# A change to a kernel

A Trainium2 kernel in Tile for eight cores. Each change is traced through the code before it is run; then its result is given, and at the end why.

## The inputs

From the reference program:

~~~python
D_MODEL = 1024
BATCH = 1
SEQ = 256
DEPTH = 2
HEAD_DIM = 64
A_HEADS = 8
B_HEADS = 4
C_HEADS = 4
A_WIDTH = A_HEADS * HEAD_DIM
B_WIDTH = B_HEADS * HEAD_DIM
C_WIDTH = C_HEADS * HEAD_DIM
MIX_WIDTH = A_WIDTH + B_WIDTH + C_WIDTH
MOBA_BLOCK = 256
MOBA_TOPK = 3
MOBA_QCHUNK = 128
RET_CHUNK = 256
MLSTM_CHUNK = 128
PAD_MULT = 256
CONV_K = 4
RMS_EPS = 1e-6
HEAD_NORM_EPS = 1e-5
ROPE_BASE = 10000.0
SPLIT_SIZES = [A_WIDTH] * 4 + [B_WIDTH] * 4 + [C_WIDTH] * 5 + [C_HEADS, C_HEADS]
N_IN = sum(SPLIT_SIZES)
kernel_name = "hymba_style_moba_retention_mlstm_trunk"
_drawn_inputs = setup_float32
def setup_float32(seed: int = 0) -> dict:
    key = jax.random.key(0)
    ks = jax.random.split(key, 12)
    f32 = jnp.float32
    x = jax.random.normal(ks[0], (BATCH, SEQ, D_MODEL), f32)
    norm_w = 1.0 + 0.02 * jax.random.normal(ks[1], (DEPTH, D_MODEL), f32)
    w_in = jax.random.normal(ks[2], (DEPTH, D_MODEL, N_IN), f32) * D_MODEL ** -0.5
    conv_w = jax.random.normal(ks[3], (DEPTH, CONV_K, 2 * C_WIDTH), f32) * CONV_K ** -0.5
    conv_b = 0.02 * jax.random.normal(ks[4], (DEPTH, 2 * C_WIDTH), f32)
    i_bias = 0.1 * jax.random.normal(ks[5], (DEPTH, C_HEADS), f32)
    f_bias = jnp.linspace(3.0, 6.0, C_HEADS, dtype=f32)[None, :] + 0.1 * jax.random.normal(ks[6], (DEPTH, C_HEADS), f32)
    gate_bias = jnp.concatenate([i_bias, f_bias], axis=-1)
    ret_norm_w = 1.0 + 0.02 * jax.random.normal(ks[7], (DEPTH, B_WIDTH), f32)
    mlstm_norm_w = 1.0 + 0.02 * jax.random.normal(ks[8], (DEPTH, C_WIDTH), f32)
    w_out = jax.random.normal(ks[9], (DEPTH, MIX_WIDTH, D_MODEL), f32) * MIX_WIDTH ** -0.5
    final_norm_w = 1.0 + 0.02 * jax.random.normal(ks[10], (D_MODEL,), f32)
    return {"x": x, "norm_w": norm_w, "w_in": w_in, "conv_w": conv_w, "conv_b": conv_b,
            "gate_bias": gate_bias, "ret_norm_w": ret_norm_w, "mlstm_norm_w": mlstm_norm_w,
            "w_out": w_out, "final_norm_w": final_norm_w}
def setup_float32(seed=0):
    import zlib
    import numpy as np
    out = dict(_drawn_inputs(seed))
    spreads = {}
    factors = {'conv_b': 5.166, 'ret_norm_w': 5.813, 'mlstm_norm_w': 7.318, 'final_norm_w': 2.912}
    for name, (base, spread) in spreads.items():
        noise = np.random.default_rng([zlib.crc32(name.encode()), seed]).standard_normal(out[name].shape)
        drawn = base * np.exp(spread * noise) if base else spread * noise
        out[name] = __import__('jax').numpy.asarray(drawn.astype(out[name].dtype))
    for name, factor in factors.items():
        out[name] = (out[name] * factor).astype(out[name].dtype)
    return out
def setup_inputs():
    return {k: jnp.asarray(v).astype(jnp.bfloat16) for k, v in setup_float32(0).items()}
~~~

## The kernel

This version passes the check below.

~~~python
import math
import numpy as np
import concourse.bass as bass
from concourse import mybir
BF = mybir.dt.bfloat16
F32 = mybir.dt.float32
ALU = mybir.AluOpType
ACTF = mybir.ActivationFunctionType
AX = mybir.AxisListType
GROUPS = [list(range(8))]
NEG = -1.0e30
def input_shard_spec():
    eight = ("core_a", "core_b", "hbm")
    return {"w_out": (None, None, eight), "final_norm_w": (eight,)}
def _tables():
    cb = np.zeros((8, 128, 512), np.float32)
    fl = np.zeros((8, 128, 12), np.float32)
    theta = 1.0 / (10000.0 ** np.linspace(0.0, 1.0, 32))
    ang = np.arange(256)[None, :] * theta[:, None]
    cos, sin = np.cos(ang), np.sin(ang)
    cos64 = np.concatenate([cos, cos], 0)
    sin64 = np.concatenate([sin, -sin], 0)
    for r in range(8):
        slope = 2.0 ** (-(r + 1))
        fl[r, 64, 8:12] = (-slope, 0.0, 0.0, 1.0)
        fl[r, 65, 8:12] = (0.0, 1.0, slope, 0.0)
        if r < 4:
            cb[r, :, 0:256] = np.concatenate([cos64, cos64], 0)
            cb[r, :, 256:512] = np.concatenate([sin64, sin64], 0)
            fl[r, :, 1] = 1.0
            fl[r, :, 3] = 20.0
            fl[r, :, 7] = math.log(2.0 ** (5.0 + r) - 1.0)
        else:
            fl[r, :, 0] = 1.0
            fl[r, :, 2] = 0.5
            fl[r, :, 5] = 2.0
    return cb, fl
def kernel(tc, ins, outs):
    import ml_dtypes
    nc = tc.nc
    x, w_in, w_out = ins["x"], ins["w_in"], ins["w_out"]
    out = outs[0]
    V, S, G, T = nc.vector, nc.scalar, nc.gpsimd, nc.tensor
    cb_np, fl_np = _tables()
    cb_d = nc.inline_tensor(cb_np.astype(ml_dtypes.bfloat16), name="cb_tab")
    fl_d = nc.inline_tensor(fl_np, name="fl_tab")
    ENG = mybir.EngineType
    with (
        tc.sbuf_pool(name="const", bufs=1) as cp,
        tc.sbuf_pool(name="work", bufs=2) as wp,
        tc.psum_pool(name="psum", bufs=1) as pp,
        tc.manual_schedule(engines={ENG.PE, ENG.DVE, ENG.Activation, ENG.SP}),
    ):
        def bank(i, dt=F32):
            return pp.tile([128, 512 if dt == F32 else 1024], dt, name=f"bank{i}", tag=f"bank{i}")
        xs = [cp.tile([128, 1024], BF, name=f"xs{b}") for b in range(2)]
        nrow = cp.tile([16, 128], BF, name="nrow")
        crow = cp.tile([16, 128], BF, name="crow")
        fl = cp.tile([128, 12], F32, name="fl")
        gb8 = cp.tile([128, 2, 8], BF, name="gb8")
        fw = cp.tile([128, 128], BF, name="fw")
        cb = cp.tile([128, 512], BF, name="cb")
        xown = cp.tile([128, 2, 128], BF, name="xown")
        Wt = [cp.tile([128, 8, 584], BF, name=f"w{l}") for l in range(2)]
        Wo = [cp.tile([128, 8, 128], BF, name=f"wo{l}") for l in range(2)]
        wv = [w_in[l].rearrange("(k p) n -> p k n", p=128) for l in range(2)]
        wgr = [cp.tile([128, 8, 8], BF, name=f"wgr{l}") for l in range(2)]
        crowf = cp.tile([16, 512], BF, name="crowf")
        onesf = cp.tile([128, 128], F32, name="onesf")
        V.memset(onesf[:], 1.0)
        zrow = cp.tile([128, 256], F32, name="zrow")
        V.memset(zrow[:], 0.0)
        onesb = cp.tile([128, 256], BF, name="onesb")
        V.memset(onesb[:], 1.0)
        hrow = cp.tile([4, 256], BF, name="hrow")
        V.memset(crow[:], 0.0)
        identf = cp.tile([128, 128], F32, name="identf")
        G.affine_select(out=identf[:], in_=onesf[:], pattern=[[1, 128]], compare_op=ALU.is_equal, fill=0.0, base=0, channel_multiplier=-1)
        tri = cp.tile([128, 128], BF, name="tri")
        G.affine_select(out=tri[:], in_=onesb[:, 0:128], pattern=[[1, 128]], compare_op=ALU.is_ge, fill=0.0, base=0, channel_multiplier=-1)
        ntri = cp.tile([128, 128], BF, name="ntri")
        G.tensor_scalar(out=ntri[:], in0=tri[:], scalar1=-1.0, scalar2=1.0, op0=ALU.mult, op1=ALU.mult)
        nones = cp.tile([128, 128], BF, name="nones")
        V.memset(nones[:], -1.0)
        cmask = cp.tile([128, 128], BF, name="cmask")
        G.affine_select(out=cmask[:], in_=zrow[:, 0:128], pattern=[[-1, 128]], compare_op=ALU.is_ge, fill=NEG, base=0, channel_multiplier=1)
        iot = cp.tile([128, 256], F32, name="iot")
        G.iota(iot[64:66, :], pattern=[[1, 256]], base=0, channel_multiplier=0, allow_small_or_imprecise_dtypes=True)
        qkx = [cp.tile([66, 256], BF, name=f"qkx{h}") for h in range(2)]
        maskE = cp.tile([128, 128], F32, name="maskE")
        G.affine_select(out=maskE[:], in_=zrow[:, 0:128], pattern=[[1, 128]], compare_op=ALU.is_ge, fill=1.0e30, base=0, channel_multiplier=-1)
        def piece(l, c0, off, n=64):
            nc.sync.dma_start(out=Wt[l][:, :, c0:c0 + n], in_=wv[l][:, :, off if isinstance(off, slice) else bass.ds(off, n)])
        def load_wo(l):
            for h in range(2):
                nc.sync.dma_start(out=Wo[l][64 * h:64 * h + 64], in_=w_out[l, 512 * h:512 * h + 512, :].rearrange("(r p) n -> p r n", p=64))
        nc.sync.dma_start(out=nrow[:], in_=ins["norm_w"].rearrange("l (k p) -> (l k) p", p=128))
        spid = nc.sync.partition_id()
        S.dma_start(out=xs[0][:], in_=x[0, 0:128, :])
        S.dma_start(out=xs[1][:], in_=x[0, 128:256, :])
        S.preload_act_table_set("natural_log_exp_and_others")
        st = spid // 4
        ubase = nc.sync.snap(spid * 64 + st * 768 + 2048)
        piece(0, 128, ubase)
        nc.sync.dma_start(out=fl[:], in_=fl_d[bass.ds(spid, 1)].rearrange("o p n -> p (o n)"))
        nc.sync.dma_start(out=gb8[:], in_=ins["gate_bias"][:, :].unsqueeze(0).to_broadcast([128, 2, 8]))
        with nc.allow_non_contiguous_dma(reason="gate columns"):
            nc.sync.dma_start(out=wgr[0][:], in_=wv[0][:, :, 4352:4360])
        piece(0, 192, ubase + 256)
        G.dma_start(out=crowf[0:8, :], in_=ins["conv_w"].rearrange("l j c -> (l j) c"))
        G.dma_start(out=crowf[8:10, :], in_=ins["conv_b"][:, :])
        ugate = nc.sync.snap(spid * 64 + st * 1024 + 2816)
        abase = nc.sync.snap(spid * 64)
        vpid = nc.vector.partition_id()
        vc = nc.vector.snap(vpid % 4)
        vc64 = nc.vector.snap((vpid % 4) * 64)
        vn1 = nc.vector.snap(vpid + 8)
        G.dma_start(out=hrow[0:2, :], in_=ins["ret_norm_w"][:, :])
        G.dma_start(out=hrow[2:4, :], in_=ins["mlstm_norm_w"][:, :])
        nc.sync.dma_start(out=cb[:], in_=cb_d[bass.ds(spid, 1)].rearrange("o p n -> p (o n)"))
        piece(0, 0, abase)
        piece(0, 64, abase + 512)
        piece(0, 448, ubase + 512)
        piece(0, 512, ubase + 768)
        piece(0, 384, abase + 1024)
        piece(0, 320, ugate)
        piece(0, 256, abase + 1536)
        load_wo(0)
        nc.sync.dma_start(out=xown[:], in_=x[0].rearrange("(b p) d -> p b d", p=128)[:, :, bass.ds(spid * 128, 128)])
        def warm(n, cols=256):
            wps = bank(7)
            for _ in range(n):
                T.matmul(wps[:, 0:cols], lhsT=onesb[:, 0:128], rhs=onesb[:, 0:cols], start=True, stop=True)
        eps6 = cp.tile([128, 1], F32, name="eps6")
        V.memset(eps6[:], 1e-6)
        eps5 = cp.tile([128, 1], F32, name="eps5")
        V.memset(eps5[:], 1e-5)
        yU = cp.tile([128, 2, 128], F32, name="yU")
        V.memset(yU[:], 0.0)
        pexp = cp.tile([128, 2], F32, name="pexp")
        V.memset(pexp[:], -0.5)
        pbs = [cp.tile([128, 260], BF, name=f"pb{l}") for l in range(2)]
        for l in range(2):
            V.memset(pbs[l][:, 0:4], 0.0)
        vt = [cp.tile([128, 2, 130], BF, name=f"v{l}") for l in range(2)]
        identb = cp.tile([128, 128], BF, name="identb")
        V.tensor_copy(identb[:], identf[:])
        ident = identb[:]
        permb = cp.tile([128, 128], BF, name="permb")
        pv = permb[:].rearrange("p (g h c) -> p g h c", g=2, h=2)
        iv = identf[:].rearrange("p (g h c) -> p g h c", g=2, h=2)
        V.tensor_copy(pv[:, :, 0, :], iv[:, :, 1, :])
        V.tensor_copy(pv[:, :, 1, :], iv[:, :, 0, :])
        perm = permb[:]
        warm(8)
        ncp = bank(6, BF)
        T.transpose(ncp[:, 0:16], nrow[:, :], ident[0:16, 0:16])
        ncol = cp.tile([128, 16], F32, name="ncol")
        V.tensor_copy(ncol[:], ncp[:, 0:16])
        hT0 = cp.tile([128, 8, 256], BF, name="hT0")
        ss0 = cp.tile([128, 2], F32, name="ss0")
        tps = [[(bank(2, BF), 0), (bank(3, BF), 4)], [(bank(4, BF), 0), (bank(5, BF), 4), (bank(1, BF), 6)]]
        for b in range(2):
            junk = wp.tile([128, 1024], BF, name="junk")
            S.activation(junk[:], xs[b][:], ACTF.Square, accum_out=ss0[:, b:b + 1])
        def tp(b, k, n=1):
            p, k0 = [g for g in tps[b] if g[1] <= k][-1]
            return p[:, (k - k0) * 128:(k - k0 + n) * 128]
        def tposes(b):
            for k in range(8):
                T.transpose(tp(b, k), xs[b][:, k * 128:(k + 1) * 128], ident)
        def evac(b, k0, k1):
            V.tensor_tensor(out=hT0[:, k0:k1, b * 128:(b + 1) * 128], in0=tp(b, k0, k1 - k0).rearrange("p (k t) -> p k t", t=128),
                            in1=ncol[:, k0:k1].unsqueeze(2).to_broadcast([128, k1 - k0, 128]), op=ALU.mult)
        def evac_act(b, k):
            S.activation(hT0[:, k, b * 128:(b + 1) * 128], tp(b, k), ACTF.Copy, scale=ncol[:, k:k + 1])
        def wgate(l):
            V.tensor_scalar(out=Wt[l][:, :, 576:578], in0=wgr[l][:].rearrange("p k (a c) -> p k a c", a=2)[:, :, :, bass.ds(vc, 1)].rearrange("p k a c -> p k (a c)"), scalar1=fl[:, 0:1], scalar2=None, op0=ALU.mult)
        def rs_from(dst, src, eps, scale):
            S.activation(dst, src, ACTF.Ln, bias=eps[:], scale=scale)
            S.activation(dst, dst, ACTF.Exp, scale=-0.5)
        gb = cp.tile([128, 2, 2], F32, name="gb")
        dg = cp.tile([128, 2, 5, 128], BF, name="dg")
        ccol = cp.tile([128, 10], F32, name="ccol")
        cols = cp.tile([128, 16], F32, name="cols")
        nw1 = cp.tile([128, 1], F32, name="nw1")
        hwu = cp.tile([128, 2], F32, name="hwu")
        hcol = cp.tile([128, 4], F32, name="hcol")
        hsel = cp.tile([4, 128], BF, name="hsel")
        V.memset(hsel[:, 0:64], 0.0)
        tposes(0)
        evac(0, 0, 4)
        tposes(1)
        evac(0, 4, 8)
        warm(6)
        rc0 = cp.tile([128, 2], F32, name="rc0")
        evac_act(1, 6)
        S.activation(rc0[:], ss0[:], ACTF.Ln, bias=eps6[:], scale=1.0 / 1024.0)
        evac_act(1, 7)
        S.activation(rc0[:], rc0[:], ACTF.Exp, scale=-0.5)
        evac(1, 0, 4)
        wgate(0)
        evac(1, 4, 6)
        RB0 = cp.tile([128, 256], F32, name="RB0")
        tab = cp.tile([128, 2, 256], BF, name="tab")
        ccols = [ccol, cp.tile([128, 10], F32, name="ccol1")]
        def diags(l):
            if l:
                V.tensor_copy(ccols[1][:], ccol[:])
            ccol_ = ccols[l]
            for j in (4, 0, 1, 2):
                c = ccol_[:, 8 + l:9 + l] if j == 4 else ccol_[:, 4 * l + j:4 * l + j + 1]
                G.tensor_scalar(out=dg[:, l, j, :], in0=ident, scalar1=c, scalar2=1.0, op0=ALU.mult, op1=ALU.mult)
        def mktab(l):
            V.tensor_scalar(out=tab[:, l, :], in0=cb[:, 0:256], scalar1=ccol[:, 4 * l + 3:4 * l + 4], scalar2=None, op0=ALU.add)
        def consts_b():
            h2 = wp.tile([128, 2], F32, name="h2")
            G.tensor_scalar(out=hwu[:], in0=hcol[:, 0:2], scalar1=fl[:, 1:2], scalar2=0.5, op0=ALU.mult, op1=ALU.mult)
            G.tensor_scalar(out=h2[:], in0=hcol[:, 2:4], scalar1=fl[:, 0:1], scalar2=0.5, op0=ALU.mult, op1=ALU.mult)
            G.tensor_tensor(out=hwu[:], in0=hwu[:], in1=h2[:], op=ALU.add)
        def make_layer(l, hT, RB, rc):
            w = Wt[l]
            t = {}
            B2 = [128, 2, 64]
            def sb(name, shape, dt=F32):
                t[name] = wp.tile(shape, dt, name=name)
                return t[name]
            def proj(dst, c0, ks=range(8)):
                for k in ks:
                    T.matmul(dst, lhsT=w[:, k, c0:c0 + 128], rhs=hT[:, k, :], start=(k == 0), stop=(k == 7))
            def gates(b):
                t[f"gp{b}"] = bank(3 if b else 0)
                for k in range(8):
                    T.matmul(t[f"gp{b}"][:, 0:2], lhsT=hT[:, k, b * 128:(b + 1) * 128], rhs=w[:, k, 576:578], start=(k == 0), stop=(k == 7))
            def if2(b):
                if b == 0:
                    sb("if2", [128, 2, 2])
                V.scalar_tensor_tensor(out=t["if2"][:, b, :], in0=t[f"gp{b}"][:, 0:2], scalar=rc[:, b:b + 1], in1=gb[:, l, :], op0=ALU.mult, op1=ALU.add)
            def af():
                i = t["if2"]
                af = sb("af", [128, 2])
                V.scalar_tensor_tensor(out=af[:], in0=i[:, :, 1], scalar=-1.0, in1=i[:, :, 1], op0=ALU.mult, op1=ALU.max)
                S.activation(af[:], af[:], ACTF.Exp, scale=-1.0)
                S.activation(af[:], af[:], ACTF.Ln, bias=1.0)
            def set0():
                S.preload_act_table_set("exp_and_others")
            def set6():
                S.preload_act_table_set("natural_log_exp_and_others")
            def ihl():
                h = sb("ih", [128, 2, 2], BF)
                V.tensor_copy(h[:, 0, :], t["if2"][:, :, 0])
                V.tensor_tensor(out=h[:, 1, :], in0=t["if2"][:, :, 0], in1=h[:, 0, :], op=ALU.subtract)
            def lf():
                h, f = sb("lh", [128, 2, 2], BF), sb("lf", [128, 2])
                V.scalar_tensor_tensor(out=h[:, 0, :], in0=t["if2"][:, :, 1], scalar=0.0, in1=t["af"][:], op0=ALU.min, op1=ALU.subtract)
                V.scalar_tensor_tensor(out=f[:], in0=t["if2"][:, :, 1], scalar=0.0, in1=t["af"][:], op0=ALU.min, op1=ALU.subtract)
                V.tensor_tensor(out=h[:, 1, :], in0=f[:], in1=h[:, 0, :], op=ALU.subtract)
            def abi():
                t["ab"] = p = bank(4)
                for b in range(2):
                    for j in range(2):
                        T.matmul(p[:, b * 128:(b + 1) * 128], lhsT=t["ih"][:, j, b:b + 1].to_broadcast([128, 128]), rhs=ident, start=(j == 0 and b == 0), stop=False)
            def abf():
                p, h = t["ab"], t["lh"]
                for j in range(2):
                    last = j == 1
                    T.matmul(p[:, 0:128], lhsT=h[:, j, 0:1].to_broadcast([128, 128]), rhs=ntri[:], start=False, stop=False)
                    T.matmul(p[:, 128:256], lhsT=h[:, j, 0:1].to_broadcast([128, 128]), rhs=nones[:], start=False, stop=False)
                    T.matmul(p[:, 128:256], lhsT=h[:, j, 1:2].to_broadcast([128, 128]), rhs=ntri[:], start=False, stop=last)
            def fp():
                t["fp"] = p = bank(0)
                h = t["lh"]
                for j in range(2):
                    T.matmul(p[:, 0:2], lhsT=tri[:], rhs=h[:, j, :], start=(j == 0), stop=False)
                for j in range(2):
                    T.matmul(p[:, 1:2], lhsT=onesb[:, 0:128], rhs=h[:, j, 0:1], start=False, stop=(j == 1))
            def ac():
                V.tensor_tensor(out=sb("ac", [128, 2])[:], in0=t["if2"][:, :, 0], in1=t["fp"][:, 0:2], op=ALU.subtract)
            def fc():
                V.tensor_scalar(out=sb("fc", [128, 2])[:], in0=t["fp"][:, 0:2], scalar1=-1.0, scalar2=math.log(2.0), op0=ALU.mult, op1=ALU.add)
            def scan():
                V.tensor_tensor_scan(out=sb("mx", [128, 384])[:, 0:256], data0=t["ab"][:, 0:256], data1=zrow[:], initial=0.0, op0=ALU.max, op1=ALU.max)
            def mrow():
                h = sb("mh", [1, 2, 256], BF)
                S.copy(h[:, 0, :], t["mx"][0:1, 0:256])
                G.tensor_tensor(out=h[:, 1, :], in0=t["mx"][0:1, 0:256], in1=h[:, 0, :], op=ALU.subtract)
            def mp():
                t["mp"] = p = bank(7)
                for b in range(2):
                    for j in range(2):
                        T.matmul(p[:, b:b + 1], lhsT=t["mh"][:, j, b * 128:(b + 1) * 128], rhs=onesb[0:1, 0:1], start=(b == 0 and j == 0), stop=(b == 1 and j == 1))
            def masks():
                mx = t["mx"]
                V.tensor_tensor(out=mx[:, 256:384], in0=mx[:, 128:256], in1=maskE[:], op=ALU.add)
                G.tensor_tensor(out=mx[:, 0:128], in0=mx[:, 0:128], in1=maskE[:], op=ALU.add)
            def exps():
                et = sb("et", [128, 384])
                S.activation(et[:, 256:384], t["mx"][:, 256:384], ACTF.Exp, bias=t["ac"][:, 1:2], scale=-1.0)
                S.activation(et[:, 0:256], t["mx"][:, 0:256], ACTF.Exp, bias=t["ac"][:, 0:1], scale=-1.0)
            def flo():
                f = sb("flo", [128, 2])
                for b in range(2):
                    S.activation(f[:, b:b + 1], t["mp"][:, b:b + 1], ACTF.Exp, scale=-1.0, bias=t["fc"][:, b:b + 1])
            def pu(ks):
                if 0 in ks:
                    t["pu"] = bank(1)
                proj(t["pu"][:, 0:256], 128, ks)
            def pb():
                V.tensor_tensor(out=pbs[l][:, 4:260], in0=t["pu"][:, 0:256], in1=RB[:], op=ALU.mult)
            def upre():
                t["up"] = p = bank(3)
                T.matmul(p[:, 0:256], lhsT=dg[:, l, 4, :], rhs=onesb[:, 0:256], start=True, stop=False)
            def conv():
                p = t["up"]
                for j in range(3):
                    T.matmul(p[:, 0:256], lhsT=dg[:, l, j, :], rhs=pbs[l][:, 1 + j:257 + j], start=False, stop=False)
                T.matmul(p[:, 0:256], lhsT=ident, rhs=t["pc"][:], start=False, stop=False)
                T.matmul(p[:, 0:256], lhsT=perm, rhs=t["psn"][:], start=False, stop=True)
            def eu():
                S.activation(sb("eu", [128, 256])[:], t["up"][:, 0:256], ACTF.Tanh, bias=fl[:, 3:4], scale=fl[:, 2:3])
            def quku():
                V.scalar_tensor_tensor(out=sb("qu", [64, 256], BF)[:], in0=t["eu"][0:64], scalar=1.0, in1=t["up"][0:64, 0:256], op0=ALU.add, op1=ALU.mult)
                V.scalar_tensor_tensor(out=sb("ku", [64, 256], BF)[:], in0=t["eu"][64:128], scalar=1.0, in1=t["up"][64:128, 0:256], op0=ALU.add, op1=ALU.mult)
            def su():
                t["su"] = p = bank(0)
                T.matmul(p[:, 0:256], lhsT=t["ku"][:, 0:128], rhs=t["qu"][:], start=True, stop=True)
                T.matmul(p[:, 256:384], lhsT=t["ku"][:, 128:256], rhs=t["qu"][:, 128:256], start=True, stop=True)
            def pa(ks):
                if 0 in ks:
                    t["pa"] = bank(5)
                proj(t["pa"][:, 0:256], 0, ks)
            def qa():
                t["qa"] = qkx[0]
                V.scalar_tensor_tensor(out=t["qa"][0:64, :], in0=t["pa"][0:64, 0:256], scalar=0.125, in1=RB[0:64, :], op0=ALU.mult, op1=ALU.mult)
            def ka():
                t["ka"] = qkx[1]
                V.tensor_tensor(out=t["ka"][0:64, :], in0=t["pa"][64:128, 0:256], in1=RB[64:128, :], op=ALU.mult)
            def sam():
                t["sa"] = p = bank(1)
                T.matmul(p[:, 0:128], lhsT=ident, rhs=cmask[:], start=True, stop=False)
                T.matmul(p[:, 256:384], lhsT=ident, rhs=cmask[:], start=False, stop=False)
            def sa():
                p, q, k = t["sa"], t["qa"], t["ka"]
                T.matmul(p[:, 0:128], lhsT=q[:, 0:128], rhs=k[:, 0:128], start=False, stop=False)
                for i in range(2):
                    T.matmul(p[:, 128 + 128 * i:256 + 128 * i], lhsT=q[:, 128:256], rhs=k[:, 128 * i:128 * i + 128], start=False, stop=(i == 1))
            def nm():
                n = sb("nm", [128, 2])
                V.tensor_reduce(out=n[:, 0:1], in_=t["sa"][:, 0:128], axis=AX.X, op=ALU.max, negate=True)
                V.tensor_reduce(out=n[:, 1:2], in_=t["sa"][:, 128:384], axis=AX.X, op=ALU.max, negate=True)
            def pm():
                p, s = sb("pm", [128, 384], BF), sb("sm", [128, 2])
                S.activation(p[:, 0:128], t["sa"][:, 0:128], ACTF.Exp, bias=t["nm"][:, 0:1], accum_out=s[:, 0:1])
                S.activation(p[:, 128:384], t["sa"][:, 128:384], ACTF.Exp, bias=t["nm"][:, 1:2], accum_out=s[:, 1:2])
            def ptp():
                t["ptp"] = p = bank(5, BF)
                for i in range(3):
                    T.transpose(p[:, i * 128:(i + 1) * 128], t["pm"][:, i * 128:(i + 1) * 128], ident)
            def pt():
                S.copy(sb("pt", [128, 384], BF)[:], t["ptp"][:, 0:384])
            def tok(b, ks=range(8)):
                if 0 in ks:
                    t[f"tk{b}"] = bank(6 if b else 2)
                for k in ks:
                    T.matmul(t[f"tk{b}"][:, 0:192], lhsT=hT[:, k, b * 128:(b + 1) * 128], rhs=w[:, k, 384:576], start=(k == 0), stop=(k == 7))
            def tok1a():
                tok(1, range(4))
            def tok1b():
                tok(1, range(4, 8))
            def pc():
                V.tensor_tensor(out=sb("pc", [128, 256], BF)[:], in0=pbs[l][:, 4:260], in1=tab[:, l, :], op=ALU.mult)
            def psn():
                (G if l else V).tensor_tensor(out=sb("psn", [128, 256], BF)[:], in0=pbs[l][:, 4:260], in1=cb[:, 256:512], op=ALU.mult)
            def vv(b):
                S.activation(vt[l][:, b, 0:128], t[f"tk{b}"][:, 0:128], ACTF.Copy, scale=rc[:, b:b + 1])
            def vvv(b):
                V.tensor_scalar(out=vt[l][:, b, 0:128], in0=t[f"tk{b}"][:, 0:128], scalar1=rc[:, b:b + 1], scalar2=None, op0=ALU.mult)
            def arc():
                G.tensor_scalar(out=sb("arc", [128, 2])[:], in0=rc[:], scalar1=fl[:, 2:3], scalar2=1.0, op0=ALU.mult, op1=ALU.mult)
                G.tensor_scalar(out=sb("hrc", [128, 2])[:], in0=rc[:], scalar1=0.5, scalar2=1.0, op0=ALU.mult, op1=ALU.mult)
            def eo(b):
                if b == 0:
                    sb("eo", [128, 2, 64])
                S.activation(t["eo"][:, b, :], t[f"tk{b}"][:, 128:192], ACTF.Tanh, bias=fl[:, 3:4], scale=t["arc"][:, b:b + 1])
            def wm():
                V.scalar_tensor_tensor(out=sb("wm", [128, 384], BF)[:], in0=t["su"][:, 0:384], scalar=0.03125, in1=t["et"][:], op0=ALU.mult, op1=ALU.mult)
            def ou():
                t["ou"] = p = bank(4)
                m, v = t["wm"], vt[l]
                T.matmul(p[:, 0:65], lhsT=m[:, 0:128], rhs=v[:, 0, 64:129], start=True, stop=True)
                T.matmul(p[:, 66:131], lhsT=m[:, 128:256], rhs=v[:, 0, 64:129], start=True, stop=False)
                T.matmul(p[:, 66:131], lhsT=m[:, 256:384], rhs=v[:, 1, 64:129], start=False, stop=True)
            def hh1():
                ouv = t["ou"][:, 0:132].rearrange("p (b c) -> p b c", b=2)
                dd, d1 = sb("dd", [128, 2]), sb("d1", [128, 2])
                V.tensor_tensor(out=d1[:], in0=ouv[:, :, 64], in1=t["flo"][:], op=ALU.max)
                h = sb("hh", B2)
                V.scalar_tensor_tensor(out=h[:], in0=t["eo"][:], scalar=1.0, in1=ouv[:, :, 0:64], op0=ALU.add, op1=ALU.mult)
                V.scalar_tensor_tensor(out=dd[:], in0=ouv[:, :, 64], scalar=-1.0, in1=d1[:], op0=ALU.mult, op1=ALU.max)
                G.tensor_tensor(out=dd[:], in0=dd[:], in1=dd[:], op=ALU.mult)
            def hh2():
                h = t["hh"]
                bs, mv, q4 = sb("bs", [128, 2, 6]), sb("mv", [128, 2, 2]), sb("q4", [128, 2])
                for b in range(2):
                    V.bn_stats(out=bs[:, b, :], in_=h[:, b, :])
                for b in range(2):
                    V.bn_aggr(out=mv[:, b, :], in_=bs[:, b, :])
                V.scalar_tensor_tensor(out=q4[:], in0=t["dd"][:], scalar=1e-5, in1=mv[:, :, 1], op0=ALU.mult, op1=ALU.add)
                rq = sb("rq", [128, 2])
                G.tensor_tensor(out=rq[:], in0=q4[:], in1=pexp[:], op=ALU.pow)
                G.tensor_tensor(out=rq[:], in0=rq[:], in1=rc[:], op=ALU.mult)
            def rqa():
                V.reciprocal(t["sm"][:], t["sm"][:])
                V.tensor_tensor(out=sb("rqa", [128, 2])[:], in0=rc[:], in1=t["sm"][:], op=ALU.mult)
            def oa():
                t["oa"] = p = bank(0)
                q, v = t["pt"], vt[l]
                T.matmul(p[:, 0:64], lhsT=q[:, 0:128], rhs=v[:, 0, 0:64], start=True, stop=True)
                T.matmul(p[:, 64:128], lhsT=q[:, 128:256], rhs=v[:, 0, 0:64], start=True, stop=False)
                T.matmul(p[:, 64:128], lhsT=q[:, 256:384], rhs=v[:, 1, 0:64], start=False, stop=True)
            def gg(b):
                t[f"gg{b}"] = p = bank(3 if b else 2)
                for k in range(8):
                    T.matmul(p[:, 0:128], lhsT=hT[:, k, b * 128:(b + 1) * 128], rhs=w[:, k, 256:384], start=(k == 0), stop=(k == 7))
            def eg(b):
                if b == 0:
                    sb("eg", [128, 2, 128])
                S.activation(t["eg"][:, b, :], t[f"gg{b}"][:, 0:128], ACTF.Tanh, scale=t["hrc"][:, b:b + 1])
            def sg(b):
                if b == 0:
                    sb("sg", [128, 2, 128])
                V.scalar_tensor_tensor(out=t["sg"][:, b, :], in0=t["eg"][:, b, :], scalar=1.0, in1=t[f"gg{b}"][:, 0:128], op0=ALU.add, op1=ALU.mult)
            def ya():
                y = sb("yA", B2, BF)
                for b in range(2):
                    V.scalar_tensor_tensor(out=y[:, b, :], in0=t["oa"][:, 64 * b:64 * b + 64], scalar=t["rqa"][:, b:b + 1], in1=t["sg"][:, b, 0:64], op0=ALU.mult, op1=ALU.mult)
            def yt():
                u = sb("yt", B2)
                for b in range(2):
                    V.scalar_tensor_tensor(out=u[:, b, :], in0=t["hh"][:, b, :], scalar=t["mv"][:, b, 0:1], in1=t["sg"][:, b, 64:128], op0=ALU.subtract, op1=ALU.mult)
            def yu():
                V.tensor_tensor(out=yU[:, :, 64:128], in0=t["yt"][:], in1=t["rq"][:].unsqueeze(2).to_broadcast(B2), op=ALU.mult)
            def yma():
                yp = bank(1, BF)
                for b in range(2):
                    T.transpose(yp[0:64, b * 128:(b + 1) * 128], t["yA"][:, b, :], ident)
                S.activation(yma_[l][:], yp[0:64, 0:256], ACTF.Copy, scale=0.5)
            def ymu():
                yp = [bank(5), bank(6)]
                for b in range(2):
                    T.transpose(yp[b][:, 0:128], yU[:, b, :], identf[:])
                S.activation(ymu_[l][0][64:128, :], yp[0][64:128, 0:128], ACTF.Copy, scale=hwu[64:128, l:l + 1])
                V.tensor_scalar(out=ymu_[l][1][64:128, :], in0=yp[1][64:128, 0:128], scalar1=hwu[64:128, l:l + 1], scalar2=None, op0=ALU.mult)
            env = dict(locals())
            env["warm"] = warm
            return lambda names: [env[n.split(":")[0]](*([eval(n.split(":")[1])] if ":" in n else [])) for n in names.split()] and t
        yma_ = [cp.tile([64, 256], BF, name=f"yma{l}") for l in range(2)]
        ymu_ = [[cp.tile([128, 128], BF, name=f"ymu{l}{b}") for b in range(2)] for l in range(2)]
        yas = [cp.tile([128, 8, 256], BF, name=f"yas{l}") for l in range(2)]
        def split_gather(l):
            def run():
                y = yas[l]
                dst = [y[0:64], y[64:128, :, 0:128], y[64:128, :, 128:256]]
                src = [yma_[l][:], ymu_[l][0][64:128, :], ymu_[l][1][64:128, :]]
                with tc.collective(replica_groups=GROUPS, shared_outs=dst, sems=3) as cc:
                    incs = [cc.remote_dma_broadcast_einops(dst[i], src[i], remote_sem=cc.sems[i], repeat="R p f -> S p R f") for i in range(3)]
                    for i in range(3):
                        cc.wait_inc(cc.sems[i], incs[i], acquire=[dst[i]])
                return y
            return run
        def gather(dst, src):
            with tc.collective(replica_groups=GROUPS, shared_outs=[dst], sems=1) as cc:
                (recv,) = cc.sems
                inc = cc.remote_dma_broadcast_einops(dst, src, remote_sem=recv, repeat="R p f -> S p R f")
                cc.wait_inc(recv, inc, acquire=[dst])
        def w2_piece(i, held=False):
            if i == 0:
                with nc.allow_non_contiguous_dma(reason="gate columns"):
                    nc.sync.dma_start(out=wgr[1][:], in_=wv[1][:, :, 4352:4360])
                return
            v1 = [(128, ubase), (192, ubase + 256), (448, ubase + 512), (512, ubase + 768), (384, abase + 1024), (0, abase), (64, abase + 512), (320, ugate), (256, abase + 1536)][i - 1]
            if held is not False:
                V.tensor_copy(Wt[1][64:128, 0, v1[0]:v1[0] + 2], held)
            piece(1, *v1)
        for i in range(6):
            w2_piece(i)
        def rc_split(rc, l):
            h = cp.tile([128, 2, 2], BF, name=f"rch{l}")
            def hi():
                V.tensor_copy(h[:, 0, :], rc[:])
            def lo():
                V.tensor_tensor(out=h[:, 1, :], in0=rc[:], in1=h[:, 0, :], op=ALU.subtract)
            return h, hi, lo
        def rb_mm(h):
            rb = bank(6)
            for b in range(2):
                for j in range(2):
                    T.matmul(rb[:, b * 128:(b + 1) * 128], lhsT=h[:, j, b:b + 1].to_broadcast([128, 128]), rhs=ident, start=(j == 0), stop=(j == 1))
            return rb
        rch0, rhi0, rlo0 = rc_split(rc0, 0)
        L = make_layer(0, hT0, RB0, rc0)
        def mkgb(l):
            V.scalar_tensor_tensor(out=gb[:, l, :], in0=gb8[:, l, :].rearrange("p (a c) -> p a c", a=2)[:, :, bass.ds(vc, 1)].rearrange("p a c -> p (a c)"), scalar=fl[:, 0:1], in1=fl[:, 6:8], op0=ALU.mult, op1=ALU.add)
        L("gates:0 gates:1")
        mkgb(0)
        rhi0()
        L("if2:0")
        rlo0()
        L("pu:range(8) if2:1 af")
        rb = rb_mm(rch0)
        V.tensor_copy(crow[0:10, 0:64], crowf[0:10, bass.ds(vc64, 64)])
        V.tensor_copy(crow[0:10, 64:128], crowf[0:10, 256:512][:, bass.ds(vc64, 64)])
        S.copy(RB0[:], rb[:, 0:256])
        L("ihl")
        ccp = bank(2, BF)
        T.transpose(ccp[:, 0:16], crow[:, :], ident[0:16, 0:16])
        L("abi warm:3 lf set0")
        V.tensor_scalar(out=ccol[:], in0=ccp[:, 0:10], scalar1=fl[:, 0:1], scalar2=None, op0=ALU.mult)
        diags(0)
        for h in range(2):
            G.tensor_scalar(out=qkx[h][64:66, :], in0=iot[64:66, :], scalar1=fl[64:66, 8 + 2 * h:9 + 2 * h], scalar2=fl[64:66, 9 + 2 * h:10 + 2 * h], op0=ALU.mult, op1=ALU.add)
        for l in range(2):
            for b in range(2):
                G.tensor_copy(vt[l][:, b, 128:129], fl[:, 5:6])
        L("pb arc abf fp")
        mktab(0)
        L("pc psn scan pa:range(4) upre conv pa:range(4,8) warm:3 ac fc masks")
        L("eu exps mrow quku qa ka su sam sa tok:0 tok:1 wm nm vv:0 eo:0 vvv:1")
        mkgb(1)
        diags(1)
        V.tensor_copy(hsel[:, 64:128], hrow[:, bass.ds(vc64, 64)])
        hcp = bank(7, BF)
        T.transpose(hcp[:, 16:20], hsel[:, :], ident[0:4, 0:4])
        V.tensor_copy(hcol[:], hcp[:, 16:20])
        consts_b()
        L("pm mp flo eo:1")
        V.tensor_copy(nw1[:], ncol[:, bass.ds(vn1, 1)])
        L("gg:0 ou ptp gg:1 hh1 hh2 pt eg:0 eg:1 rqa sg:0 oa sg:1 ya yt warm:6")
        ga = split_gather(0)
        L("yma warm:3 yu ymu set6 warm:9")
        for i in (6, 7):
            w2_piece(i, ymu_[0][1][64:128, 0:2])
        mktab(1)
        wgate(1)
        ya0 = ga()
        x1p = [bank(0), bank(2)]
        for b in range(2):
            T.matmul(x1p[b][:, 0:128], lhsT=xown[:, b, :], rhs=ident, start=True, stop=False)
        for b in range(2):
            for r in range(8):
                T.matmul(x1p[b][:, 0:128], lhsT=Wo[0][:, r, :], rhs=ya0[:, r, b * 128:(b + 1) * 128], start=False, stop=(r == 7))
        x1n = [cp.tile([128, 128], BF, name=f"x1n{b}") for b in range(2)]
        x1m = cp.tile([128, 256], BF, name="x1m")
        sq = cp.tile([128, 256], BF, name="sq")
        for b in range(2):
            if b:
                V.tensor_scalar(out=x1n[b][:], in0=x1p[b][:, 0:128], scalar1=nw1[:], scalar2=None, op0=ALU.mult)
            else:
                S.activation(x1n[b][:], x1p[b][:, 0:128], ACTF.Copy, scale=nw1[:])
            S.activation(sq[:, b * 128:(b + 1) * 128], x1p[b][:, 0:128], ACTF.Square)
        warm(4)
        sp_ = bank(6)
        for b in range(2):
            T.matmul(sp_[:, b:b + 1], lhsT=sq[:, b * 128:(b + 1) * 128], rhs=onesb[:, 0:1], start=True, stop=True)
        warm(3)
        ssm = cp.tile([128, 2], F32, name="ssm")
        V.tensor_copy(ssm[:], sp_[:, 0:2])
        for b in range(2):
            V.tensor_copy(x1m[:, b * 128:(b + 1) * 128], x1p[b][:, 0:128])
        hT1 = cp.tile([128, 8, 256], BF, name="hT1")
        ssa = cp.tile([128, 8, 2], F32, name="ssa")
        with tc.collective(replica_groups=GROUPS, shared_outs=[hT1[:], ssa[:]], sems=3) as cc:
            incs = []
            for b in range(2):
                incs.append(cc.remote_dma_broadcast_einops(hT1[:, :, b * 128:(b + 1) * 128], x1n[b][:], remote_sem=cc.sems[b], repeat="R p f -> S p R f"))
            inc2 = cc.remote_dma_broadcast_einops(ssa[:], ssm[:], remote_sem=cc.sems[2], repeat="R p f -> S p R f")
            cc.wait_inc(cc.sems[0], incs[0], acquire=[hT1[:, :, 0:128]])
            cc.wait_inc(cc.sems[1], incs[1], acquire=[hT1[:, :, 128:256]])
            cc.wait_inc(cc.sems[2], inc2, acquire=[ssa[:]])
        ss1 = cp.tile([128, 2], F32, name="ss1")
        L = None
        V.tensor_reduce(out=ss1[:], in_=ssa[:].rearrange("p r b -> p b r"), axis=AX.X, op=ALU.add)
        rc1 = cp.tile([128, 2], F32, name="rc1")
        rs_from(rc1[:], ss1[:], eps6, 1.0 / 1024.0)
        RB1 = cp.tile([128, 256], F32, name="RB1")
        rch1, rhi1, rlo1 = rc_split(rc1, 1)
        L = make_layer(1, hT1, RB1, rc1)
        L("gates:0 tok:0 gates:1 pu:range(5)")
        L("if2:0")
        rhi1()
        L("if2:1")
        rlo1()
        L("af")
        rb = rb_mm(rch1)
        L("pu:range(5,8) ihl")
        for i in (8, 9):
            w2_piece(i, hT1[64:128, 0, 128:130])
        V.tensor_copy(Wo[1][0:64, 0, 0:2], hT1[0:64, 0, 128:130])
        load_wo(1)
        nc.sync.dma_start(out=fw[:], in_=ins["final_norm_w"][:].unsqueeze(0).to_broadcast([128, 128]))
        S.copy(RB1[:], rb[:, 0:256])
        L("set0 lf pb abi abf fp arc vv:0 eo:0 pa:range(8) psn scan pc ac fc masks mrow qa ka upre conv eu exps tok:1 sam sa mp quku flo su gg:0 vv:1 eo:1 nm wm warm:2 ou gg:1 pm eg:0 ptp eg:1 hh1 hh2 warm:5 pt rqa oa sg:0 sg:1 ya yt warm:6")
        ga = split_gather(1)
        L("yma warm:4 yu ymu set6 warm:5")
        ya1 = ga()
        op = [bank(0), bank(2)]
        om = [cp.tile([128, 128], BF, name=f"om{b}") for b in range(2)]
        oss = [cp.tile([128, 1], F32, name=f"oss{b}") for b in range(2)]
        oma = [cp.tile([128, 8, 128], BF, name=f"oma{b}") for b in range(2)]
        osa = [cp.tile([128, 8, 1], F32, name=f"osa{b}") for b in range(2)]
        for b in range(2):
            T.matmul(op[b][:, 0:128], lhsT=x1m[:, b * 128:(b + 1) * 128], rhs=ident, start=True, stop=False)
        for b in range(2):
            for r in range(8):
                T.matmul(op[b][:, 0:128], lhsT=ya1[:, r, b * 128:(b + 1) * 128], rhs=Wo[1][:, r, :], start=False, stop=(r == 7))
        junk3 = wp.tile([128, 128], F32, name="junk3")
        for b in range(2):
            S.activation(junk3[:], op[b][:, 0:128], ACTF.Square, accum_out=oss[b][:])
            V.tensor_tensor(out=om[b][:], in0=op[b][:, 0:128], in1=fw[:], op=ALU.mult)
        with tc.collective(replica_groups=GROUPS, shared_outs=[oma[0][:], oma[1][:], osa[0][:], osa[1][:]], sems=4) as cc:
            dsts = (osa[0], oma[0], osa[1], oma[1])
            incs = [cc.remote_dma_broadcast_einops(d[:], m[:], remote_sem=cc.sems[i], repeat="R p f -> S p R f") for i, (d, m) in enumerate(zip(dsts, (oss[0], om[0], oss[1], om[1])))]
            for i, d in enumerate(dsts):
                cc.wait_inc(cc.sems[i], incs[i], acquire=[d[:]])
        st_ = cp.tile([128, 2], F32, name="st")
        fin = cp.tile([128, 2, 1024], BF, name="fin")
        def rstd(b):
            V.tensor_reduce(out=st_[:, b:b + 1], in_=osa[b][:].rearrange("p r o -> p o r"), axis=AX.X, op=ALU.add)
            rs_from(st_[:, b:b + 1], st_[:, b:b + 1], eps6, 1.0 / 1024.0)
        def emit(b, c0, c1, e):
            V.tensor_scalar(out=fin[:, b, 128 * c0:128 * c1], in0=oma[b][:, c0:c1].rearrange("p r d -> p (r d)"), scalar1=st_[:, b:b + 1], scalar2=None, op0=ALU.mult)
            e.dma_start(out=out[0, b * 128:(b + 1) * 128, 128 * c0:128 * c1], in_=fin[:, b, 128 * c0:128 * c1])
        rstd(0)
        rstd(1)
        emit(0, 0, 2, nc.sync)
        emit(0, 2, 8, S)
        emit(1, 0, 4, nc.sync)
        emit(1, 4, 8, S)
~~~

## The check

Each version is built for the chip and then run in the instruction-level simulator with its race detector on. The run must end, and the outputs must be finite and agree with the reference within bounds. A version can fail by a data race, a semaphore race, a deadlock, NaN or inf, wrong values, a read of memory that it has not written, or a refusal by the build. The simulator fills memory that was never written with NaN and refuses most reads of bytes that still belong to an earlier tile. Tile gives a tile its slot at its first write; tiles of one tag take their slots in the order in which the code first writes them, while other ready work may be reordered; a deadlock over slots is found when the kernel is built.

## Change 1, to the kernel above

~~~diff
--- before.py
+++ after.py
@@ -208,9 +208,12 @@
             if l:
                 V.tensor_copy(ccols[1][:], ccol[:])
             ccol_ = ccols[l]
-            for j in (4, 0, 1, 2):
+            for j in (4, 0) if l == 0 else (4, 0, 1, 2):
                 c = ccol_[:, 8 + l:9 + l] if j == 4 else ccol_[:, 4 * l + j:4 * l + j + 1]
                 G.tensor_scalar(out=dg[:, l, j, :], in0=ident, scalar1=c, scalar2=1.0, op0=ALU.mult, op1=ALU.mult)
+        def dgv():
+            for j in (1, 2, 3):
+                V.tensor_scalar(out=dg[:, 0, j, :], in0=ident, scalar1=ccol[:, j:j + 1], scalar2=None, op0=ALU.mult)
         def mktab(l):
             V.tensor_scalar(out=tab[:, l, :], in0=cb[:, 0:256], scalar1=ccol[:, 4 * l + 3:4 * l + 4], scalar2=None, op0=ALU.add)
         def consts_b():
@@ -254,7 +257,8 @@
                 h, f = sb("lh", [128, 2, 2], BF), sb("lf", [128, 2])
                 V.scalar_tensor_tensor(out=h[:, 0, :], in0=t["if2"][:, :, 1], scalar=0.0, in1=t["af"][:], op0=ALU.min, op1=ALU.subtract)
                 V.scalar_tensor_tensor(out=f[:], in0=t["if2"][:, :, 1], scalar=0.0, in1=t["af"][:], op0=ALU.min, op1=ALU.subtract)
-                V.tensor_tensor(out=h[:, 1, :], in0=f[:], in1=h[:, 0, :], op=ALU.subtract)
+            def lf2():
+                V.tensor_tensor(out=t["lh"][:, 1, :], in0=t["lf"][:], in1=t["lh"][:, 0, :], op=ALU.subtract)
             def abi():
                 t["ab"] = p = bank(4)
                 for b in range(2):
@@ -310,10 +314,12 @@
             def upre():
                 t["up"] = p = bank(3)
                 T.matmul(p[:, 0:256], lhsT=dg[:, l, 4, :], rhs=onesb[:, 0:256], start=True, stop=False)
+            def conv3():
+                p = t["up"]
+                for j in range(3 if l else 4):
+                    T.matmul(p[:, 0:256], lhsT=dg[:, l, j, :], rhs=pbs[l][:, 1 + j:257 + j], start=False, stop=False)
             def conv():
                 p = t["up"]
-                for j in range(3):
-                    T.matmul(p[:, 0:256], lhsT=dg[:, l, j, :], rhs=pbs[l][:, 1 + j:257 + j], start=False, stop=False)
                 T.matmul(p[:, 0:256], lhsT=ident, rhs=t["pc"][:], start=False, stop=False)
                 T.matmul(p[:, 0:256], lhsT=perm, rhs=t["psn"][:], start=False, stop=True)
             def eu():
@@ -368,7 +374,7 @@
             def tok1b():
                 tok(1, range(4, 8))
             def pc():
-                V.tensor_tensor(out=sb("pc", [128, 256], BF)[:], in0=pbs[l][:, 4:260], in1=tab[:, l, :], op=ALU.mult)
+                V.tensor_tensor(out=sb("pc", [128, 256], BF)[:], in0=pbs[l][:, 4:260], in1=tab[:, l, :] if l else cb[:, 0:256], op=ALU.mult)
             def psn():
                 (G if l else V).tensor_tensor(out=sb("psn", [128, 256], BF)[:], in0=pbs[l][:, 4:260], in1=cb[:, 256:512], op=ALU.mult)
             def vv(b):
@@ -522,20 +528,19 @@
         for l in range(2):
             for b in range(2):
                 G.tensor_copy(vt[l][:, b, 128:129], fl[:, 5:6])
-        L("pb arc abf fp")
-        mktab(0)
-        L("pc psn scan pa:range(4) upre conv pa:range(4,8) warm:3 ac fc masks")
-        L("eu exps mrow quku qa ka su sam sa tok:0 tok:1 wm nm vv:0 eo:0 vvv:1")
+        L("lf2 pb arc abf fp")
+        dgv()
+        L("pc psn scan upre conv3 pa:range(4) conv pa:range(4,8) ac fc masks")
         mkgb(1)
-        diags(1)
         V.tensor_copy(hsel[:, 64:128], hrow[:, bass.ds(vc64, 64)])
         hcp = bank(7, BF)
         T.transpose(hcp[:, 16:20], hsel[:, :], ident[0:4, 0:4])
+        L("warm:3 eu exps mrow quku qa ka tok:0 su tok:1 sam sa wm nm vv:0 eo:0 vv:1 eo:1")
         V.tensor_copy(hcol[:], hcp[:, 16:20])
+        V.tensor_copy(nw1[:], ncol[:, bass.ds(vn1, 1)])
+        diags(1)
         consts_b()
-        L("pm mp flo eo:1")
-        V.tensor_copy(nw1[:], ncol[:, bass.ds(vn1, 1)])
-        L("gg:0 ou ptp gg:1 hh1 hh2 pt eg:0 eg:1 rqa sg:0 oa sg:1 ya yt warm:6")
+        L("pm gg:0 mp flo ou ptp gg:1 hh1 hh2 pt eg:0 eg:1 rqa sg:0 oa sg:1 ya yt warm:4")
         ga = split_gather(0)
         L("yma warm:3 yu ymu set6 warm:9")
         for i in (6, 7):
@@ -599,7 +604,7 @@
         load_wo(1)
         nc.sync.dma_start(out=fw[:], in_=ins["final_norm_w"][:].unsqueeze(0).to_broadcast([128, 128]))
         S.copy(RB1[:], rb[:, 0:256])
-        L("set0 lf pb abi abf fp arc vv:0 eo:0 pa:range(8) psn scan pc ac fc masks mrow qa ka upre conv eu exps tok:1 sam sa mp quku flo su gg:0 vv:1 eo:1 nm wm warm:2 ou gg:1 pm eg:0 ptp eg:1 hh1 hh2 warm:5 pt rqa oa sg:0 sg:1 ya yt warm:6")
+        L("set0 lf lf2 pb abi abf fp arc vv:0 eo:0 pa:range(8) psn scan pc ac fc masks mrow qa ka upre conv3 conv eu exps tok:1 sam sa mp quku flo su gg:0 vv:1 eo:1 nm wm warm:2 ou gg:1 pm eg:0 ptp eg:1 hh1 hh2 warm:5 pt rqa oa sg:0 sg:1 ya yt warm:6")
         ga = split_gather(1)
         L("yma warm:4 yu ymu set6 warm:5")
         ya1 = ga()
~~~

### Trace

1. The hunks, in order.
 - `diags`: layer 0 now builds only `dg[:, 0, 4]` and `dg[:, 0, 0]` on the Pool engine. New `dgv` builds `dg[:, 0, 1..3]` on VectorE from `ccol[:, 1..3]`.
 - `lf` loses its last line. It becomes `lf2`, which touches `lh` and `lf` in pool `wp`.
 - `conv` is split into `conv3` (four taps in layer 0, three in layer 1) and `conv` (`pc`, `psn`), both on the `up` tile in bank 3.
 - `pc` reads `cb[:, 0:256]` in layer 0 instead of `tab[:, 0, :]`.
 - The layer 0 driver drops `mktab(0)`, adds `lf2`, `dgv()` and `conv3`, and moves `su`, `tok`, `eo:1`, `gg:0`, `diags(1)`, `nw1` and warms. The `hcp` transpose (bank 7) now comes before an `L(...)` beginning with `warm:3` (bank 7), and the read of `hcp` comes after that `L`.
 - The layer 1 driver gains `lf2` and `conv3`.

2. Arithmetic of the tap change. Previously `pc` was pb·(cb + c3), where `mktab` added `ccol[:, 4*l+3]`. Now layer 0 has pb·cb plus a fourth tap.
 - `range(3 if l else 4)` gives j = 0, 1, 2, 3 with windows `1:257`, `2:258`, `3:259`, `4:260`.
 - The tile `pbs[l]` is 260 wide, so j = 3 ends exactly at its edge and is the current sample, which is what `pc` reads.
 - The scalar for j = 3 is `ccol[:, 3:4]`, the same column `mktab(0)` used. The sum is the same up to bf16 rounding of the diagonal.

3. Are all `dg` slices of layer 0 written? The tile is `[128, 2, 5, 128]`, so index 3 exists. The Pool engine writes 4 and 0; `dgv` writes 1, 2, 3. `dgv()` runs before `upre conv3` in the code, and `ccol` is written before `diags(0)`. `tensor_scalar` from bf16 `ident` with an fp32 `[128,1]` scalar in SBUF is an ordinary VectorE form. In layer 1, `diags(1)` still writes 4, 0, 1, 2, and `conv3` reads 0, 1, 2. This is complete.

4. Does any read of `tab[:, 0, :]` remain? `pc` reads `tab[:, l, :] if l else cb[:, 0:256]`, so slice 0 has no reader. `mktab(1)` still writes slice 1 before layer 1.

5. `lf2`: `sb("lh", ...)` and `sb("lf", ...)` put the tiles into `t`, and `lf2` looks up `t["lh"]` and `t["lf"]`. The function names live in `env`, a separate dict, so `lf` the tile and `lf` the function do not clash. Layer 0 runs `lf`, then `lf2` before `abf` and `fp`; layer 1 runs `lf lf2` before both. Both halves of `lh` are written before the matmuls that read them.

6. Accumulation in bank 3: `upre` opens with `start=True`, `conv3` accumulates with false flags, and `conv` ends with `stop=True` on the `perm` matmul. Between `conv3` and `conv` stands `pa:range(4)`, which goes to bank 5, so its `start=True` clears bits of another bank only. The Trainium skill's PSUM page says the clearing covers the bank that holds the output. The sum in bank 3 survives.

7. Bank reuse of the moved steps other than bank 7.
 - `tok:0` takes bank 2 after `ccp`, whose only reader is the `ccol` line, earlier on VectorE.
 - `su` takes bank 0 after `fp`, read by `ac` and `fc`, which precede it.
 - `tok:1` takes bank 6 after `rb`, read by `S.copy(RB0...)` earlier.
 - `sam` takes bank 1 after `pu`, read by `pb` earlier.
 - `gg:0` takes bank 2 after `vv:0 eo:0`, which read tk0 in the preceding list.
 - `ou` takes bank 4 after `ab`, read by `scan`.
 In each, the old tile's last reader stands in the code before the new tile's first write, and depends on nothing later.

8. Bank 7, layer 0. The lines in code order:
 - `hcp = bank(7, BF)`
 - `T.transpose(hcp[:, 16:20], hsel[:, :], ident[0:4, 0:4])`
 - `L("warm:3 eu exps mrow quku qa ka tok:0 su tok:1 sam sa wm nm vv:0 eo:0 vv:1 eo:1")`
 - `V.tensor_copy(hcol[:], hcp[:, 16:20])`
 `warm` executes `wps = bank(7)`, then three matmuls into it. The pool is `bufs=1` and the tag is `bank7`, so one slot serves both tiles. Question: can `wps` get its slot while `hcp` still has a reader to come? A tile's release depends on all its accessors, and one of them is the `hcol` copy. Therefore the first matmul of `warm:3` waits for the `hcol` copy.

9. When can the `hcol` copy run? `tc.manual_schedule(engines={ENG.PE, ENG.DVE, ENG.Activation, ENG.SP})` fixes TensorE and VectorE to the written order. VectorE after `hsel` is:
 - `quku` (two instructions), which needs `eu`, which needs `conv`: TensorE work before the warm, so it can proceed.
 - `qa`, `ka`, which need `pa`: TensorE work before the warm, so they can proceed.
 - `wm`, which reads `t["su"][:, 0:384]` and `et`.
 - `nm`, which reads `t["sa"]`.
 - the `hcol` copy.
 The layer 0 list now uses `vv`, not `vvv`, so nothing more of VectorE stands between.

10. Where does `su` stand on TensorE? The order is: the `hcp` transpose, 3 warm matmuls, 8 of `tok:0`, 2 of `su`, 8 of `tok:1`, `sam`, `sa`. So `su` is behind the warm matmuls.
 The cycle: warm matmul 1 waits for the bank 7 slot, hence for the `hcol` copy. The `hcol` copy is behind `wm` on VectorE. `wm` waits for `su`. `su` is behind warm matmul 1 on TensorE. Every link is on a fixed-order engine or is a data or slot dependency.

11. Could reordering break the cycle? The Pool engine is the only compute engine left to the scheduler, and no link of the cycle runs on it. Tiles of one tag are first written in code order, so `wps` cannot precede `hcp`, and the transpose is already earlier on TensorE. A second slot does not exist with `bufs=1`. No timing dissolves it.

12. Cross-check against the earlier arrangement: there the `hcol` copy followed the transpose at once, with no bank 7 tile between, and the next one was `mp`. Layer 1 keeps `mp quku flo ... warm:2`, where `flo`, the reader of `mp`, comes before the warm, and `flo` needs only `mp` and `fc`. In layer 0 `mp flo` also comes before `warm:4`. Bank 7 is crossed only at `hcp`.

13. Remaining moves: `nw1` is copied before the collective and before `x1n` uses it. `consts_b()` follows `hcol` and precedes `ymu`, which uses `hwu`. `diags(1)` reads `ccol`, final since before layer 0's `conv3`. None of these adds a fault.

14. Weighing: the arithmetic, the operands and the other banks hold. One fault is certain on every schedule: `warm:3` was put between the write and the read of `hcp` in the single bank 7 slot, with `su` behind the warm and `wm` ahead of the read. The scheduler cannot place the slot release, so the forecast is a deadlock over slots found when the kernel is built.

Verdict before the run: it deadlocks (chance of passing: 3 in 100).

### Result

The version deadlocked.

~~~text
concourse.bass_interp.DeadlockException: Deadlock detected!
Tile bank7_406 (needed by I-407, InstMatmult from kernel.py::133) is waiting for a slot of tag 'bank7' (without tag= or offset=, a tile's tag is its name) of pool 'psum' (bufs=1); all of that tag's slots are held by bank7_404.
If the tiles on a line above must be live at the same time, raise bufs= for their tag or give some of them another tag.
Core 0, ins I-408, InstMatmult from kernel.py::133 deadlocked waiting for instruction I-407, InstMatmult from kernel.py::133 to start in instruction I-408
Core 0, ins I-409, InstMatmult from kernel.py::133 deadlocked waiting for instruction I-408, InstMatmult from kernel.py::133 to start in instruction I-409
Core 0, ins I-425, InstMatmult from kernel.py::371 deadlocked waiting for instruction I-409, InstMatmult from kernel.py::133 to start in instruction I-425
Core 0, ins I-426, InstMatmult from kernel.py::371 deadlocked waiting for instruction I-425, InstMatmult from kernel.py::371 to start in instruction I-426
Core 0, ins I-427, InstMatmult from kernel.py::371 deadlocked waiting for instruction I-426, InstMatmult from kernel.py::371 to start in instruction I-427
Core 0, ins I-432, InstMatmult from kernel.py::371 deadlocked waiting for instruction I-431, InstMatmult from kernels/tile_own_4
~~~

## Trying a fix

Steps 8 to 11 found this fault. I-407 is the first matmul of `warm:3`, and I-408 and I-409 the next two; `bank7_406` is `wps`, and `bank7_404`, which holds the slot, is `hcp`. The repair puts the `hcol` copy ahead of that list on VectorE.

~~~diff
--- before.py
+++ after.py
@@ -536,6 +536,6 @@
         hcp = bank(7, BF)
         T.transpose(hcp[:, 16:20], hsel[:, :], ident[0:4, 0:4])
+        V.tensor_copy(hcol[:], hcp[:, 16:20])
         L("warm:3 eu exps mrow quku qa ka tok:0 su tok:1 sam sa wm nm vv:0 eo:0 vv:1 eo:1")
-        V.tensor_copy(hcol[:], hcp[:, 16:20])
         V.tensor_copy(nw1[:], ncol[:, bass.ds(vn1, 1)])
         diags(1)
~~~

The `hcol` copy now needs only the `hcp` transpose and VectorE work ahead of it, none of which needs `warm:3`, so the bank 7 slot comes free. The next tile of that bank, `mp`, follows warm matmuls that have no reader. The remaining risk is a slot fault in another moved bank, or bf16 rounding of the fourth tap's diagonal. Recounting banks 0 to 6 shows no cycle, so a pass is likely. Chance of passing: 91 in 100.

The patched version passed the check.

The pass confirms that the ring is gone and that the change's numbers stay within the bounds; the patched version was not run on a chip. The patch cures the fault for the check. `quku` now stands on VectorE behind a copy that waits for the transpose, which itself stands behind `pa` on TensorE. Moving the `hcp` tile and transpose after the list would serve too. The forecast's "bf16 rounding of the fourth tap's diagonal" is no risk: `ccol` holds bf16 weights times 0 or 1.

## Why change 1 failed

A one-slot tag passes to its next tile only after the last accessor of the tile before, since a tile's release depends on all its accessors; that is Tile's own rule. With TensorE and VectorE held to written order, the last reader must not wait for anything behind the new tile's first write. Before the change the `hcol` copy directly followed the transpose, with no bank 7 tile between, and that protected these lines.

On a chip. The build stops while the instructions are being ordered, so no program exists and nothing reaches a chip.

The trace in hindsight. The forecast was right, and for the right cause. Steps 8 to 11 decided it. Step 12 holds: in both layers `flo`, the reader of `mp`, comes before the next warm. Step 2 names the wrong rounding: `ccol` holds bf16 weights times 0 or 1, so the bf16 diagonal is exact, and what changes is that the product of `pb` with the fourth weight is no longer rounded to bf16 in `pc`. The result settles the question in step 8 about the slot; the pass of the patched version settles that the arithmetic of the moved fourth tap is within the bounds.

To carry over. When a fixed-order kernel moves a filler or step that takes a one-slot tag, check that no accessor of the previous tile waits for the new tile's first write or for an instruction behind it, either through its own operands or through work ahead of it on its engine.
